# A change to a kernel

A Trainium2 kernel in Tile for eight cores. Each change is traced through the code before it is run; then its result is given, and at the end why.

## The reference

~~~python
import jax, jax.numpy as jnp
from jax import lax
import numpy as np
D_MODEL = 1024
BATCH = 1
SEQ = 256
DEPTH = 1
D_MIX = D_MODEL
ATTN_HEADS = 8
HEAD_DIM = 64
D_ATTN = ATTN_HEADS * HEAD_DIM
CONV_GROUPS = 8
D_CONV = D_MIX - D_ATTN
CONV_WIDTH = 3
IDX_HEADS = 8
IDX_DIM = 64
MAX_TOPK = 256
Q_BLOCK = 128
PEER_HEADS = 8
PEER_KEYS = 128
PEER_EXPERTS = PEER_KEYS * PEER_KEYS
PEER_HALF = 128
PEER_QDIM = 2 * PEER_HALF
PEER_TOPK = 16
EPS = 1e-6
SPLITS = [D_ATTN, D_ATTN, D_ATTN, D_CONV, D_CONV, D_CONV, IDX_HEADS * IDX_DIM, IDX_DIM, IDX_HEADS]
D_IN = sum(SPLITS)
kernel_name = "hybrid_dsa_shortconv_peer_block"
def rms_norm(x, w):
    xf = x.astype(jnp.float32)
    y = xf * lax.rsqrt(jnp.mean(xf * xf, axis=-1, keepdims=True) + EPS)
    return (y * w.astype(jnp.float32)).astype(x.dtype)
def _gather_rows(t, idx):
    return jax.vmap(lambda tb, ib: tb[ib])(t, idx)
def dsa_attention(q, k, v, iq, ik, iw):
    B, L = q.shape[0], q.shape[1]
    topk = min(MAX_TOPK, L // 4)
    n_blocks = L // Q_BLOCK
    s_pos = jnp.arange(L)
    att_scale = HEAD_DIM ** -0.5
    idx_scale = (IDX_DIM ** -0.5) * (IDX_HEADS ** -0.5)
    def block_fn(blk):
        start = blk * Q_BLOCK
        qb = lax.dynamic_slice_in_dim(q, start, Q_BLOCK, axis=1)
        iqb = lax.dynamic_slice_in_dim(iq, start, Q_BLOCK, axis=1)
        iwb = lax.dynamic_slice_in_dim(iw, start, Q_BLOCK, axis=1)
        t_pos = start + jnp.arange(Q_BLOCK)
        rel = jax.nn.relu(jnp.einsum('bqhd,bsd->bqhs', iqb, ik).astype(jnp.float32))
        score = jnp.einsum('bqhs,bqh->bqs', rel, iwb.astype(jnp.float32)) * idx_scale
        causal = s_pos[None, None, :] <= t_pos[None, :, None]
        score = jnp.where(causal, score, -jnp.inf)
        _, sel = lax.top_k(score, topk)
        k_sel = _gather_rows(k, sel)
        v_sel = _gather_rows(v, sel)
        logits = jnp.einsum('bqhd,bqkhd->bhqk', qb, k_sel).astype(jnp.float32) * att_scale
        valid = (sel <= t_pos[None, :, None])[:, None, :, :]
        logits = jnp.where(valid, logits, -jnp.inf)
        p = jax.nn.softmax(logits, axis=-1).astype(v.dtype)
        o = jnp.einsum('bhqk,bqkhd->bqhd', p, v_sel)
        return o.reshape(B, Q_BLOCK, ATTN_HEADS * HEAD_DIM)
    out = lax.map(block_fn, jnp.arange(n_blocks))
    return out.transpose(1, 0, 2, 3).reshape(B, L, ATTN_HEADS * HEAD_DIM)
def short_conv(b_gate, c_gate, xc, conv_w, conv_b):
    L = xc.shape[1]
    u = c_gate * xc
    up = jnp.pad(u, ((0, 0), (CONV_WIDTH - 1, 0), (0, 0)))
    y = conv_b
    for j in range(CONV_WIDTH):
        y = y + conv_w[j] * up[:, j:j + L]
    return b_gate * y
def peer_ffn(h, peer_wq, peer_subkeys, peer_u, peer_v):
    B, L, D = h.shape
    n_blocks = L // Q_BLOCK
    hb_all = h.reshape(B, n_blocks, Q_BLOCK, D).transpose(1, 0, 2, 3)
    def block_fn(hb):
        q = (hb @ peer_wq).reshape(B, Q_BLOCK, PEER_HEADS, 2, PEER_HALF)
        s = jnp.einsum('bqhpd,hpnd->bqhpn', q, peer_subkeys).astype(jnp.float32)
        vals, idx = lax.top_k(s, PEER_TOPK)
        combo = vals[..., 0, :, None] + vals[..., 1, None, :]
        ids = idx[..., 0, :, None] * PEER_KEYS + idx[..., 1, None, :]
        combo = combo.reshape(B, Q_BLOCK, PEER_HEADS, PEER_TOPK * PEER_TOPK)
        ids = ids.reshape(B, Q_BLOCK, PEER_HEADS, PEER_TOPK * PEER_TOPK)
        top_s, pos = lax.top_k(combo, PEER_TOPK)
        expert = jnp.take_along_axis(ids, pos, axis=-1)
        g = jax.nn.softmax(top_s, axis=-1).astype(hb.dtype)
        u_sel = peer_u[expert]
        a = jax.nn.gelu(jnp.einsum('bqhkd,bqd->bqhk', u_sel, hb))
        v_sel = peer_v[expert]
        return jnp.einsum('bqhk,bqhkd->bqd', g * a, v_sel)
    out = lax.map(block_fn, hb_all)
    return out.transpose(1, 0, 2, 3).reshape(B, L, D)
def setup_float32(seed: int = 0) -> dict:
    key = jax.random.key(0)
    ks = jax.random.split(key, 20)
    f32 = jnp.float32
    nrm = lambda k, shape, s: jax.random.normal(k, shape, f32) * s
    return {
        "x": nrm(ks[0], (BATCH, SEQ, D_MODEL), 1.0),
        "c": nrm(ks[1], (BATCH, D_MODEL), 1.0),
        "norm1_w": 1.0 + nrm(ks[2], (D_MODEL,), 0.02),
        "norm2_w": 1.0 + nrm(ks[3], (D_MODEL,), 0.02),
        "w_ada": nrm(ks[4], (D_MODEL, 6 * D_MODEL), D_MODEL ** -0.5),
        "b_ada": nrm(ks[5], (6 * D_MODEL,), 0.02),
        "w_in": nrm(ks[6], (D_MODEL, D_IN), D_MODEL ** -0.5),
        "q_norm_w": 1.0 + nrm(ks[7], (HEAD_DIM,), 0.02),
        "k_norm_w": 1.0 + nrm(ks[8], (HEAD_DIM,), 0.02),
        "conv_w": nrm(ks[9], (CONV_WIDTH, D_CONV), CONV_WIDTH ** -0.5),
        "conv_b": nrm(ks[10], (D_CONV,), 0.01),
        "attn_out_norm_w": 1.0 + nrm(ks[11], (D_ATTN,), 0.02),
        "conv_out_norm_w": 1.0 + nrm(ks[12], (D_CONV,), 0.02),
        "w_out": nrm(ks[13], (D_MIX, D_MODEL), D_MIX ** -0.5),
        "peer_wq": nrm(ks[14], (D_MODEL, PEER_HEADS * PEER_QDIM), D_MODEL ** -0.5),
        "peer_subkeys": nrm(ks[15], (PEER_HEADS, 2, PEER_KEYS, PEER_HALF), PEER_HALF ** -0.5),
        "peer_u": nrm(ks[16], (PEER_EXPERTS, D_MODEL), D_MODEL ** -0.5),
        "peer_v": nrm(ks[17], (PEER_EXPERTS, D_MODEL), PEER_HEADS ** -0.5),
    }
def reference_float32(x, c, norm1_w, norm2_w, w_ada, b_ada, w_in, q_norm_w, k_norm_w,
              conv_w, conv_b, attn_out_norm_w, conv_out_norm_w, w_out,
              peer_wq, peer_subkeys, peer_u, peer_v):
    B, L, _ = x.shape
    mod = jax.nn.silu(c) @ w_ada + b_ada
    shift1, scale1, gate1, shift2, scale2, gate2 = [m[:, None, :] for m in jnp.split(mod, 6, axis=-1)]
    for _ in range(DEPTH):
        h = rms_norm(x, norm1_w) * (1.0 + scale1) + shift1
        proj = h @ w_in
        offs = np.cumsum(SPLITS)[:-1].tolist()
        q, k, v, cb, cc, cx, iq, ik, iw = jnp.split(proj, offs, axis=-1)
        q = rms_norm(q.reshape(B, L, ATTN_HEADS, HEAD_DIM), q_norm_w)
        k = rms_norm(k.reshape(B, L, ATTN_HEADS, HEAD_DIM), k_norm_w)
        v = v.reshape(B, L, ATTN_HEADS, HEAD_DIM)
        iq = iq.reshape(B, L, IDX_HEADS, IDX_DIM)
        y_attn = dsa_attention(q, k, v, iq, ik, iw)
        y_conv = short_conv(cb, cc, cx, conv_w, conv_b)
        y_mix = jnp.concatenate([rms_norm(y_attn, attn_out_norm_w),
                                 rms_norm(y_conv, conv_out_norm_w)], axis=-1)
        x = x + gate1 * (y_mix @ w_out)
        h2 = rms_norm(x, norm2_w) * (1.0 + scale2) + shift2
        x = x + gate2 * peer_ffn(h2, peer_wq, peer_subkeys, peer_u, peer_v)
    return x
_drawn_inputs = setup_float32
def setup_float32(seed=0):
    import zlib
    import numpy as np
    out = dict(_drawn_inputs(seed))
    spreads = {}
    factors = {'norm2_w': 10.736,
     'q_norm_w': 8.0,
     'k_norm_w': 8.0,
     'conv_b': 8.0,
     'attn_out_norm_w': 12.183,
     'conv_out_norm_w': 13.36}
    for name, (base, spread) in spreads.items():
        noise = np.random.default_rng([zlib.crc32(name.encode()), seed]).standard_normal(out[name].shape)
        drawn = base * np.exp(spread * noise) if base else spread * noise
        out[name] = __import__('jax').numpy.asarray(drawn.astype(out[name].dtype))
    for name, factor in factors.items():
        out[name] = (out[name] * factor).astype(out[name].dtype)
    return out
def setup_inputs():
    return {k: jnp.asarray(v).astype(jnp.bfloat16) for k, v in setup_float32(0).items()}
def reference(**inputs):
    out = reference_float32(**{k: v.astype(jnp.float32) for k, v in inputs.items()})
    return jax.tree.map(lambda v: v.astype(jnp.bfloat16), out)
~~~

## The kernel

This version passes the check below. Parts that the changes do not touch are left out, as marked.

~~~python
import numpy as np
import concourse.bass as bass
from concourse import mybir
ALL = ("core_a", "core_b", "hbm")
BF = mybir.dt.bfloat16
F32 = mybir.dt.float32
OP = mybir.AluOpType
AF = mybir.ActivationFunctionType
AX = mybir.AxisListType
ET = mybir.EngineType
GROUPS = [list(range(8))]
EPS = 1e-6
NEG = -1e30
def input_shard_spec():
    return {
        "c": (None, ALL),
        "w_ada": (ALL, None),
        "conv_w": (None, ALL),
        "conv_b": (ALL,),
        "peer_subkeys": (ALL, None, None, None),
        "peer_u": (ALL, None),
        "peer_v": (ALL, None),
    }
def kernel(tc, ins, outs):
    with tc.manual_schedule(engines={ET.PE, ET.Activation, ET.DVE, ET.SP}):
        body(tc, ins, outs)
def body(tc, ins, outs):
    nc = tc.nc
    V, S, P, PE, SY = nc.vector, nc.scalar, nc.gpsimd, nc.tensor, nc.sync
    def bc(ap, axis, n):
        a = ap.unsqueeze(axis)
        shp = list(a.shape)
        shp[axis] = n
        return a.to_broadcast(shp)
    def gate(inst, dep):
        tc.add_manual_dep(
            inst.ins,
            dep.ins.name,
            mybir.DependencyInfo(mybir.DependencyClass.Sync, mybir.DependencyReason.DATA),
            reason="pace the loads",
        )
    def dperm(ap, k):
        return ap.rearrange("p (m k) -> p k m", k=8)[:, k]
    def exchange(stream, outs_, moves, shared_ins=()):
        with tc.collective(
            replica_groups=GROUPS, shared_outs=outs_, shared_ins=list(shared_ins), sems=1, stream=stream
        ) as cc:
            (recv,) = cc.sems
            total = 0
            start = len(nc.cur_bb.bb.instructions)
            for o, i, kw in moves:
                total += cc.remote_dma_broadcast_einops(o, i, remote_sem=recv, **kw)
            triggers = [i for i in nc.cur_bb.bb.instructions[start:] if isinstance(i, mybir.InstRemoteDMABroadcastHostgenTriggerAnt)]
            extra = dict(acquire_for_writing=list(shared_ins)) if shared_ins else {}
            cc.wait_inc(recv, total, acquire=outs_, **extra)
        return triggers[-1]
    with (
        tc.sbuf_pool(name="sb", bufs=1) as sb,
        tc.sbuf_pool(name="ur", bufs=4) as urp,
# ... lines 60 to 62 left out
    ):
        pools = [sb]
        def t(shape, dt, name, tag=None):
            kw = {"tag": tag} if tag else {}
            return pools[-1].tile(shape, dt, name=name, **kw)
        early = tc.sbuf_pool(name="early", bufs=1)
        ep = early.__enter__()
        def te(shape, dt, name):
            return ep.tile(shape, dt, name=name)
        def mm_ps(name):
            return psm.tile([128, 512], F32, name=name, tag="mm")
        def ac_ps(name):
            return psv.tile([128, 512], F32, name=name, tag="acc")
        def tp_ps(name):
            return pst.tile([128, 1024], BF, name=name, tag="tp")
        c_sb = t([128, 1], BF, "c_sb")
        SY.dma_start(out=c_sb[:], in_=ins["c"][0, :].rearrange("(p o) -> p o", o=1))
        x_sb = te([128, 2, 1024], BF, "x_sb")
        for n in range(2):
            SY.dma_start(out=x_sb[:, n, :], in_=ins["x"][0][128 * n : 128 * n + 128, :])
        wada = te([128, 6144], BF, "wada")
        SY.dma_start(out=wada[:, 0:2048], in_=ins["w_ada"][:, 0:2048])
        vec = t([56, 128], BF, "vec")
        SY.dma_start(out=vec[0:48, :], in_=ins["b_ada"][:].rearrange("(k p) -> k p", p=128))
        SY.dma_start(out=vec[48:56, :], in_=ins["norm1_w"][:].rearrange("(k p) -> k p", p=128))
        pid = SY.partition_id()
        win = ins["w_in"]
        wt = te([128, 8, 520], BF, "wt")
        IQ, IK, Q, K, CC, CB, CX, VV, IW = 0, 64, 128, 192, 256, 320, 384, 448, 512
        def dyn_cols(dst, base, n):
            return SY.dma_start(
                out=wt[:, :, dst : dst + n],
                in_=win[:, bass.ds(pid * n + base, n)].rearrange("(k p) c -> p k c", p=128),
            )
        dyn_cols(IQ, 3072, 64)
        SY.dma_start(out=wt[:, :, IK : IK + 64], in_=win[:, 3584:3648].rearrange("(k p) c -> p k c", p=128))
        dyn_cols(IW, 3648, 1)
        d_q = dyn_cols(Q, 0, 64)
# ... lines 101 to 106 left out
        sk = t([128, 2, 128], BF, "sk")
        SY.dma_start(out=sk[:], in_=ins["peer_subkeys"][0].rearrange("h n m -> n h m"))
        SY.dma_start(out=wq[:], in_=ins["peer_wq"][:, bass.ds(pid * 256, 256)].rearrange("(k p) c -> p k c", p=128))
        causal = np.where(np.arange(256)[None, :] <= np.arange(256)[:, None], 0.0, NEG).astype(np.float32)
        table = np.full((8, 64, 128), NEG, np.float32)
# ... lines 112 to 116 left out
        cneg = t([64, 128], F32, "cneg")
        SY.dma_start(out=cneg[:], in_=causal_d[bass.ds(pid * 64, 64), :])
        ve2 = t([21, 128], BF, "ve2")
        V.memset(ve2[:], 0.0)
        SY.dma_start(out=wada[:, 2048:3840], in_=ins["w_ada"][:, 2048:3840])
        x_own = t([32, 1024], BF, "x_own")
        for q in range(2):
            SY.dma_start(out=x_own[16 * q : 16 * q + 16, :], in_=ins["x"][0][bass.ds(pid * 16 + 128 * q, 16), :])
        d_w2 = SY.dma_start(out=wada[:, 3840:6144], in_=ins["w_ada"][:, 3840:6144])
        wo = sb.tile([128, 8, 1024], BF, name="wo", tag="wo")
        SY.dma_start(out=wo[:, 4:7, :], in_=ins["w_out"][512:896, :].rearrange("(k p) d -> p k d", p=128))
# ... lines 128 to 130 left out
        u_sb = [urp.tile([128, 4, 1024], BF, name=f"u_sb{g}", tag="u") for g in range(4)]
        def load_u(g):
            if g:
# ... lines 134 to 141 left out
                ][0]
            return SY.dma_start(
                out=u_sb[g // 2][:, 2 * (g % 2) : 2 * (g % 2) + 2],
                in_=ins["peer_u"][256 * g : 256 * g + 256, :].rearrange("(i j) d -> j i d", j=128),
            )
        d_u = [load_u(g) for g in range(8)]
        d_v = [
            SY.dma_start(
                out=v_sb[:, 4 * g : 4 * g + 4, :],
                in_=ins["peer_v"][512 * g : 512 * g + 512, :].rearrange("(i j) d -> j i d", j=128),
            )
            for g in range(4)
# ... lines 154 to 158 left out
        S.preload_act_table_set("natural_log_exp_and_others")
        idf = t([128, 128], F32, "idf")
        P.memset(idf[:], 0.0)
        P.affine_select(
            out=idf[:], in_=idf[:], compare_op=OP.not_equal, fill=1.0, base=0, pattern=[[-1, 128]], channel_multiplier=1
        )
        qa = t([128, 1280], BF, "qa")
        qb = t([64, 1280], BF, "qb")
        V.memset(qa[:], 0.0)
        V.memset(qb[:], 0.0)
        mneg = t([64, 128], BF, "mneg")
        zer = te([128, 256], BF, "zer")
        V.memset(zer[:], 0.0)
        eps_t = t([128, 1], F32, "eps_t")
        V.memset(eps_t[:], EPS)
        onesb = t([128, 128], BF, "onesb")
        V.memset(onesb[:], 1.0)
        blk64 = t([128, 128], F32, "blk64")
        V.memset(blk64[:], 0.0)
        V.memset(blk64[0:64, 0:64], 1.0 / 64)
        V.memset(blk64[64:128, 64:128], 1.0 / 64)
        up = te([64, 258], BF, "up")
        V.memset(up[:, 0:2], 0.0)
        sco = t([64, 128], F32, "sco")
        V.memset(sco[:], 0.0)
        def rsqrt(out, in_, scale):
            S.activation(out, in_, AF.Ln, bias=eps_t[0 : out.shape[0]], scale=scale)
            S.activation(out, out, AF.Exp, scale=-0.5)
        def warm(n):
            ps = ac_ps(f"warm{len(warmed)}")
            warmed.append(0)
            for _ in range(n):
                PE.matmul(ps[:, 0:256], lhsT=zer[:, 0:128], rhs=zer[:], start=True, stop=True)
        warmed = []
        idb = t([128, 128], BF, "idb")
        V.tensor_copy(idb[:], idf[:])
        th = t([128, 1], F32, "th")
        silu = t([128, 1], F32, "silu")
        shl = t([128, 2], BF, "shl")
        V.tensor_scalar(out=th[:], in0=c_sb[:], scalar1=-1.0, scalar2=80.0, op0=OP.mult, op1=OP.min)
        S.activation(th[:], th[:], AF.Exp)
        V.tensor_scalar_add(th[:], th[:], 1.0)
        V.reciprocal(th[:], th[:])
        V.tensor_mul(silu[:], th[:], c_sb[:])
        V.tensor_copy(shl[:, 0:1], silu[:])
        V.tensor_sub(shl[:, 1:2], silu[:], shl[:, 0:1])
        def mod_mm(b0, n, name):
            ps = ac_ps("modps" + name)
            for b in range(n):
                PE.matmul(
                    ps[:, 2 * b : 2 * b + 2], lhsT=wada[:, (b0 + b) * 128 : (b0 + b + 1) * 128], rhs=shl[:], start=True, stop=True
                )
            return ps
        def mod_send(ps, n, name, stream):
            part = t([128, n], F32, "modp" + name)
            last = V.tensor_reduce(
                out=part[:], in_=ps[:, 0 : 2 * n].rearrange("p (b two) -> p b two", two=2), axis=AX.X, op=OP.add
            )
            allp = t([128, 8, n], F32, "moda" + name)
            exchange(stream, [allp[:]], [(allp[:], part[:], dict(repeat="R p f -> S p R f"))])
            return allp, last
        def mod_sum(allp, b0, n, name):
            res = t([128, n], F32, "mod" + name)
            V.tensor_reduce(out=res[:], in_=allp[:].rearrange("p r b -> p b r"), axis=AX.X, op=OP.add)
            V.tensor_add(res[:], res[:], vT[:, b0 : b0 + n])
            return res
        warm(18)
        ss = t([128, 2], F32, "ss")
        sqj = te([128, 2, 1024], BF, "sqj")
        rr = t([128, 2], F32, "rr")
        dg = te([128, 2, 2, 128], BF, "dg")
        vps = tp_ps("vps")
        PE.transpose(vps[:, 0:56], vec[:], idb[0:56, 0:56])
        vT = t([128, 56], F32, "vT")
        m1ps = mod_mm(0, 16, "1")
        def diag(n):
            rsqrt(rr[:, n : n + 1], ss[:, n : n + 1], 1.0 / 1024)
            V.tensor_scalar_mul(dg[:, n, 0, :], idf[:], rr[:, n : n + 1])
            V.scalar_tensor_tensor(
                out=dg[:, n, 1, :], in0=idf[:], scalar=rr[:, n : n + 1], in1=dg[:, n, 0, :], op0=OP.mult, op1=OP.subtract
            )
        S.activation(sqj[:, 0, :], x_sb[:, 0, :], AF.Square, accum_out=ss[:, 0:1])
        V.scalar_tensor_tensor(
            out=sqj[:, 1, :], in0=x_sb[:, 1, :], scalar=1.0, in1=x_sb[:, 1, :], op0=OP.mult, op1=OP.mult, accum_out=ss[:, 1:2]
        )
        diag(0)
        m1all, m1last = mod_send(m1ps, 16, "1", "mod1")
        gate(d_q, m1last)
        P.dma_start(out=ve2[0:8, :], in_=ins["norm2_w"][:].rearrange("(k p) -> k p", p=128))
        P.dma_start(out=ve2[8:12, :], in_=ins["attn_out_norm_w"][:].rearrange("(k p) -> k p", p=128))
        P.dma_start(out=ve2[12:16, :], in_=ins["conv_out_norm_w"][:].rearrange("(k p) -> k p", p=128))
        P.dma_start(out=ve2[16:19, 0:64], in_=ins["conv_w"][:, :])
        P.dma_start(out=ve2[19:20, 0:64], in_=ins["conv_b"][:].rearrange("(o p) -> o p", o=1))
        P.dma_start(out=ve2[20:21, 0:64], in_=ins["q_norm_w"][:].rearrange("(o p) -> o p", o=1))
        P.dma_start(out=ve2[20:21, 64:128], in_=ins["k_norm_w"][:].rearrange("(o p) -> o p", o=1))
        diag(1)
        V.tensor_copy(vT[:], vps[:, 0:56])
        xps = [mm_ps(f"xps{b}") for b in range(4)]
        for n in range(2):
            for k in range(8):
                o = xps[k // 2][:, 256 * (k % 2) + 128 * n : 256 * (k % 2) + 128 * n + 128]
                for e in range(2):
                    PE.matmul(
                        o, lhsT=x_sb[:, n, 128 * k : 128 * k + 128], rhs=dg[:, n, e, :], start=(e == 0), stop=(e == 1)
                    )
        mod1 = mod_sum(m1all, 0, 16, "1")
        a1 = t([128, 8], F32, "a1")
        V.scalar_tensor_tensor(out=a1[:], in0=mod1[:, 8:16], scalar=1.0, in1=vT[:, 48:56], op0=OP.add, op1=OP.mult)
        hh = te([128, 8, 258], BF, "hh")
        hl = te([128, 8, 256], BF, "hl")
        warm(3)
        V.tensor_copy(hh[:, :, 256], mod1[:, 0:8])
        V.tensor_sub(hh[:, :, 257], mod1[:, 0:8], hh[:, :, 256])
        iwp = pst.tile([128, 512], F32, name="iwp", tag="tp")
        for e in range(2):
            for k in range(8):
                PE.matmul(
                    iwp[:, 2:3],
                    lhsT=hh[:, k, 256 + e : 257 + e].to_broadcast([128, 128]),
                    rhs=wt[:, k, IW : IW + 1],
                    start=(e == 0 and k == 0),
                    stop=(e == 1 and k == 7),
                )
        p1 = ac_ps("p1")
        wps_ = ac_ps("wps_")
        def dummy(n):
            for _ in range(n):
                PE.matmul(wps_[:, 0:256], lhsT=zer[:, 0:128], rhs=zer[:], start=True, stop=True)
        def h_low(k):
            PE.matmul(p1[:, 0:256], lhsT=wt[:, k, IQ : IQ + 128], rhs=hl[:, k, :], start=False, stop=(k == 7))
            dummy(1)
        order = (0, 2, 4, 6, 1, 3, 5, 7)
        for j, k in enumerate(order):
            xk = xps[k // 2][:, 256 * (k % 2) : 256 * (k % 2) + 256]
            S.activation(hh[:, k, 0:256], xk, AF.Identity, scale=a1[:, k : k + 1])
            V.scalar_tensor_tensor(
                out=hl[:, k, :], in0=xk, scalar=a1[:, k : k + 1], in1=hh[:, k, 0:256], op0=OP.mult, op1=OP.subtract
            )
            PE.matmul(p1[:, 0:258], lhsT=wt[:, k, IQ : IQ + 128], rhs=hh[:, k, :], start=(j == 0), stop=False)
            if j:
                h_low(order[j - 1])
        h_low(7)
        for n in range(2):
            for e, src in enumerate((hh, hl)):
                for k in range(8):
                    PE.matmul(
                        iwp[:, n : n + 1],
                        lhsT=src[:, k, 128 * n : 128 * n + 128],
                        rhs=wt[:, k, IW : IW + 1],
                        start=(e == 0 and k == 0),
                        stop=(e == 1 and k == 7),
                    )
        dummy(5)
        hi = te([128, 256], BF, "hi")
        lo = te([128, 256], BF, "lo")
        ikh = te([64, 256], BF, "ikh")
        ikl = te([64, 256], BF, "ikl")
        def bias_of(ps, m, name):
            b_ = t([m, 1], F32, name)
            V.tensor_reduce(out=b_[:], in_=ps[0:m, 256:258], axis=AX.X, op=OP.add)
            return b_
        b1 = bias_of(p1, 128, "b1")
        S.activation(hi[:], p1[:, 0:256], AF.Identity, bias=b1[:])
        V.scalar_tensor_tensor(out=lo[:], in0=p1[:, 0:256], scalar=b1[:], in1=hi[:], op0=OP.add, op1=OP.subtract)
        S.copy(ikh[:], hi[64:128, :])
        V.tensor_copy(ikl[:], lo[64:128, :])
        iw = t([128, 3], F32, "iw")
        V.tensor_copy(iw[:], iwp[:, 0:3])
        V.tensor_scalar_add(iw[:, 0:2], iw[:, 0:2], iw[:, 2:3])
        def proj_pass(ps, col, m, src, start, stop):
            w = 258 if src is hh else 256
            for k in range(8):
                PE.matmul(
                    ps[0:m, 0:w], lhsT=wt[:, k, col : col + m], rhs=src[:, k, :], start=(start and k == 0), stop=(stop and k == 7)
                )
        scs = te([128, 384], F32, "scs")
        prods = ((hi, ikh), (lo, ikh), (hi, ikl))
        for n in range(2):
# ... lines 337 to 343 left out
            V.tensor_scalar(
                out=scs[:, off : off + w], in0=scp[:, 0:w], scalar1=0.0, scalar2=iw[:, n : n + 1], op0=OP.max, op1=OP.mult
            )
        rsum = dict(reduce="R (S p) f -> S p f", op=OP.add)
        exchange(
            "score",
            [sco[:]],
# ... lines 351 to 380 left out
        for n in range(2):
            for e in range(2):
                for k in range(8):
                    PE.matmul(
                        vp[:, 64 * n : 64 * n + 64],
                        lhsT=hh[:, k, 128 * n : 128 * n + 128] if e == 0 else hh[:, k, 256:257].to_broadcast([128, 128]),
                        rhs=wt[:, k, VV : VV + 64],
                        start=(e == 0 and k == 0),
                        stop=(e == 1 and k == 7),
# ... lines 390 to 397 left out
        qkl = te([128, 256], BF, "qkl")
        v_own = te([128, 2, 64], BF, "v_own")
        cc_sb = te([64, 256], F32, "cc_sb")
        cb_sb = te([64, 256], F32, "cb_sb")
        rsqrt(rn[:], msq[:, 0:256], 1.0)
        kall = t([128, 8, 256], BF, "kall", tag="kall")
        vall = t([128, 8, 128], BF, "vall")
        ycv = t([128, 9, 32], F32, "ycv")
        def qv(tile_):
            return tile_.rearrange("p (q s t) -> p q s t", q=2, s=8)
        a2a = dict(rearrange="R p q S t -> S p R q t")
        gath = dict(repeat="R p f -> S p R f")
        def qd(ap):
            return ap.rearrange("p r (q t) -> p r q t", q=2)
        def spread(ap):
            return ap.rearrange("p (r x) -> p r x", x=160)[:, :, 0:32].rearrange("p r (q t) -> p r q t", q=2)
        def send_qk():
            exchange(
                "qk",
                [kall[:], qa[:], qb[:]],
                [
                    (spread(qa[0:64]), qv(qkh[0:64, :]), a2a),
                    (spread(qa[64:128]), qv(qkh[0:64, :]), a2a),
                    (kall[0:64], qkh[64:128, :], gath),
                    (spread(qb[:]), qv(qkl[0:64, :]), a2a),
                    (kall[64:128], qkl[64:128, :], gath),
                ],
            )
        cps = mm_ps("cps")
        yc = te([64, 256], F32, "yc")
        cy_sb = te([64, 256], F32, "cy_sb")
        bs = {}
        cx_sb = te([64, 256], F32, "cx_sb")
        def step_b3():
            bs[3] = bias_of(p3, 128, "b3")
            S.activation(cc_sb[:], p3[0:64, 0:256], AF.Identity, bias=bs[3][0:64])
        def step_qkn():
            b4 = bias_of(p4, 64, "b4")
            V.scalar_tensor_tensor(out=qkn[:], in0=qkb[:], scalar=vB[:, 20:21], in1=rn[:], op0=OP.mult, op1=OP.mult)
            S.activation(cx_sb[:], p4[0:64, 0:256], AF.Identity, bias=b4[:])
            P.tensor_mul(up[:, 2:258], cx_sb[:], cc_sb[:])
            S.copy(qkh[:], qkn[:])
            S.copy(skT[:], skp[:, 0:256].rearrange("p (h n) -> p h n", h=2))
            S.activation(cb_sb[:], p3[64:128, 0:256], AF.Identity, bias=bs[3][64:128])
            S.copy(xo[:], xops[:, 0:256].rearrange("p (d t) -> p d t", d=8))
            S.copy(v_own[:].rearrange("p n c -> p (n c)"), vp[:, 0:128])
        def step_qkl():
            V.tensor_sub(qkl[:], qkn[:], qkh[:])
            send_qk()
        def step_up():
            for j in range(3):
                PE.matmul(cps[0:64, 0:256], lhsT=dw[:, j, :], rhs=up[:, j : j + 256], start=(j == 0), stop=(j == 2))
            S.activation(cy_sb[:], cps[0:64, 0:256], AF.Identity, bias=vB[0:64, 19:20])
            wq_transposes()
        def step_yc():
            yc_last = P.tensor_mul(yc[:], cy_sb[:], cb_sb[:])
            exchange(
                "vc",
                [ycv[:]],
                [
                    (qd(ycv[0:64, 1:9]), qv(yc[:]), a2a),
                    (qd(ycv[64:128, 0:8]), qv(yc[:]), a2a),
                ],
            )
            gate(d_wo0, yc_last)
        skT = t([128, 2, 128], BF, "skT")
        wqT = [sb.tile([128, 1024], BF, name=f"wqT{h}", tag=f"lr{h}") for h in range(2)]
# ... lines 465 to 467 left out
        keep_ps = mm_ps("keep")
        def keep(n):
            for _ in range(n):
                PE.matmul(keep_ps[:, 0:256], lhsT=zer[:, 0:128], rhs=zer[:], start=True, stop=True)
        def wq_transposes():
            for h in range(2):
                wp_ = tp_ps(f"wqp{h}")
                for k in range(8):
                    PE.transpose(wp_[:, 128 * k : 128 * k + 128], wq[:, k, 128 * h : 128 * h + 128], idb[:])
                S.copy(wqT[h][:], wp_[:])
        wqk = t([128, 8, 256], BF, "wqk")
        wqkps = {}
        def wqk_mm(k2):
            ps = mm_ps(f"wqkp{k2}")
            for kk in range(2):
                k = 2 * k2 + kk
                for h in range(2):
                    PE.matmul(
                        ps[:, 256 * kk + 128 * h : 256 * kk + 128 * h + 128],
                        lhsT=dperm(wqT[h][:], k),
                        rhs=skT[:, h, :],
                        start=True,
                        stop=True,
                    )
            wqkps[k2] = ps
        def wqk_copy(k2):
            S.copy(wqk[:, 2 * k2 : 2 * k2 + 2, :], wqkps[k2][:].rearrange("p (k n) -> p k n", k=2))
# ... lines 495 to 500 left out
        for j in range(3):
            V.tensor_scalar_mul(dw[:, j, :], idf[0:64, 0:64], vB[0:64, 16 + j : 17 + j])
        V.tensor_add(sc[:], sco[:], cneg[:])
        cur = sc[:]
        for r in range(8):
            V.max(out=m8[:, 8 * r : 8 * r + 8], in_=cur)
            if r < 7:
                nxt = scw[:, r % 2, :]
                V.match_replace(out=nxt, in_to_replace=m8[:, 8 * r : 8 * r + 8], in_values=cur, imm_value=-3e38)
                cur = nxt
            if r == 1:
                step_b3()
            if r == 2:
                step_qkn()
                keep(3)
                m2ps = mod_mm(16, 32, "2")
                step_up()
            if r == 3:
                step_qkl()
            if r == 5:
                m2all, m2_last = mod_send(m2ps, 32, "2", "mod2")
                gate(d_wo, m2_last)
                exchange("va", [vall[:]], [(vall[:], v_own[:].rearrange("p n c -> p (n c)"), gath)])
                step_yc()
        mb = t([64, 64], F32, "mb")
        mc = t([64, 64], F32, "mc")
        tau = t([64, 1], F32, "tau")
        for a in range(2):
            V.tensor_copy(mb[32 * a : 32 * a + 32], m8[32 - 32 * a : 64 - 32 * a, :])
        V.scalar_tensor_tensor(out=mc[:], in0=m8[:], scalar=-1e29, in1=mb[:, ::-1], op0=OP.max, op1=OP.max)
        V.tensor_reduce(out=tau[:], in_=mc[:], axis=AX.X, op=OP.min)
        V.tensor_scalar(out=mneg[:], in0=sc[:], scalar1=tau[:], scalar2=NEG, op0=OP.is_lt, op1=OP.mult)
        keep(2)
        lg = [ac_ps(f"lg{h}") for h in range(2)]
        for h in range(8):
            a, g = h // 4, h % 4
            w = slice(160 * h - 32 * g, 160 * h - 32 * g + 128)
            PE.matmul(lg[a][:, 0:256], lhsT=qa[:, w], rhs=kall[:, h, :], start=(g == 0), stop=False, skip_group_check=True)
        for h in range(8):
            a, g = h // 4, h % 4
            w = slice(160 * h - 32 * g, 160 * h - 32 * g + 128)
            PE.matmul(lg[a][:, 0:256], lhsT=qb[:, w], rhs=kall[0:64, h, :], start=False, stop=False, skip_group_check=True)
        def out_sums(sq, name):
            ps = mm_ps("os" + name)
            for m in range(4):
                PE.matmul(ps[:, 0:32], lhsT=onesb[:], rhs=sq[:, m, :], start=(m == 0), stop=(m == 3))
            return ps
        def out_proj(yw, k0, name):
            ps = mm_ps("op" + name)
            for d in range(8):
                for m in range(4):
                    PE.matmul(
                        ps[:, 32 * d : 32 * d + 32],
                        lhsT=wo[:, k0 + m, 128 * d : 128 * d + 128],
                        rhs=yw[:, m, :],
                        start=(m == 0),
                        stop=(m == 3),
                    )
            return ps
        ycs = ycv[:, 1:9, :].rearrange("p (m two) t -> p m two t", two=2)[:, :, 0, :]
        ywc = t([128, 4, 32], BF, "ywc")
        sqc = t([128, 4, 32], BF, "sqc")
        P.tensor_tensor(out=sqc[:], in0=ycs, in1=ycs, op=OP.mult)
        P.tensor_tensor(out=ywc[:], in0=ycs, in1=bc(vB[:, 12:16], 2, 32), op=OP.mult)
        early.__exit__(None, None, None)
        late = tc.sbuf_pool(name="late", bufs=1, reuse_waits="tile")
# ... lines 567 to 570 left out
        def u_pe(i):
            up_ = psv.tile([128, 1024], BF, name=f"ups{i}", tag="acc")
            for k in range(8):
                PE.transpose(up_[:, 128 * k : 128 * k + 128], dperm(u_sb[0][:, i, :], k), idb[:])
            for e in range(2):
                S.copy(
                    uT[:, :, 128 * i : 128 * i + 128, e],
                    up_[:].rearrange("p (k two e) -> p k two e", k=4, two=2)[:, :, e],
                )
        def u_dve(i):
            src = u_sb[i // 4][:, i % 4, :].bitcast(F32)
            return V.transpose(
                out=uTf[:, :, 128 * i : 128 * i + 128].rearrange("p k (b e) -> p b k e", b=4),
                in_=src.rearrange("p (b i k) -> p b k i", b=4, k=4),
            )
        mod2 = mod_sum(m2all, 16, 32, "2")
        g1b = bc(mod2[:, 0:8], 2, 32)
        a2 = t([128, 8], F32, "a2")
        V.scalar_tensor_tensor(out=a2[:], in0=mod2[:, 16:24], scalar=1.0, in1=vB[:, 0:8], op0=OP.add, op1=OP.mult)
        nmx = t([128, 2], F32, "nmx")
        pr = t([128, 2, 256], BF, "pr")
        zz = t([128, 2], F32, "zz")
        for h in range(2):
            for a in range(2):
                PE.matmul(
                    lg[h][:, 128 * a : 128 * a + 128],
                    lhsT=rep[:, a].rearrange("p g t -> p (g t)"),
                    rhs=mneg[:],
                    start=False,
                    stop=True,
                    skip_group_check=True,
                )
            V.tensor_reduce(out=nmx[:, h : h + 1], in_=lg[h][:, 0:256], axis=AX.X, op=OP.max, negate=True)
            S.activation(pr[:, h, :], lg[h][:, 0:256], AF.Exp, bias=nmx[:, h : h + 1], accum_out=zz[:, h : h + 1])
        osc = out_sums(sqc, "c")
        opc = out_proj(ywc, 4, "c")
        rc = t([128, 32], F32, "rc")
        rsqrt(rc[:], osc[:, 0:32], 1.0 / 512)
        pt = t([128, 4, 128], BF, "pt")
        ptps = []
        for h in range(2):
            V.reciprocal(zz[:, h : h + 1], zz[:, h : h + 1])
            V.tensor_scalar_mul(pr[:, h, :], pr[:, h, :], zz[:, h : h + 1])
            ptp = tp_ps(f"ptp{h}")
            for s in range(2):
                PE.transpose(ptp[:, 128 * s : 128 * s + 128], pr[:, h, 128 * s : 128 * s + 128], idb[:])
            ptps.append(ptp)
        V.tensor_copy(pt[:, 0:2], ptps[0][:, 0:256].rearrange("p (a b) -> p a b", a=2))
        S.copy(pt[:, 2:4], ptps[1][:, 0:256].rearrange("p (a b) -> p a b", a=2))
        def rg_mul(r_, name):
            rg = t([128, 8, 32], F32, "rg" + name)
            V.tensor_tensor(out=rg[:], in0=g1b, in1=bc(r_[:], 1, 8), op=OP.mult)
            return rg
        def op_mul(ps, rg, name):
            s_ = t([128, 8, 32], F32, "ops" + name)
            V.tensor_tensor(out=s_[:], in0=ps[:, 0:256].rearrange("p (d t) -> p d t", d=8), in1=rg[:], op=OP.mult)
            return s_
        rgc = rg_mul(rc, "c")
        oc = op_mul(opc, rgc, "c")
        ywa = t([128, 4, 32], BF, "ywa")
        sqa = t([128, 4, 32], BF, "sqa")
        for a in range(2):
            yps = ac_ps(f"yps{a}")
            for h in range(4 * a, 4 * a + 4):
                hp = 64 * (h % 2)
                hc = 32 * (h // 2 - 2 * a)
                for s in range(2):
                    PE.matmul(
                        yps[hp : hp + 64, hc : hc + 32],
                        lhsT=vall[:, h, 64 * s : 64 * s + 64],
                        rhs=pt[:, 2 * a + s, 32 * (h % 4) : 32 * (h % 4) + 32],
                        start=(s == 0),
# ... lines 643 to 645 left out
            ypv = yps[:, 0:64].rearrange("p (m t) -> p m t", m=2)
            S.activation(sqa[:, 2 * a : 2 * a + 2], ypv, AF.Square)
            V.tensor_tensor(
                out=ywa[:, 2 * a : 2 * a + 2], in0=ypv, in1=bc(vB[:, 8 + 2 * a : 10 + 2 * a], 2, 32), op=OP.mult
            )
        x1c = t([128, 8, 32], F32, "x1c")
        V.tensor_tensor(out=x1c[:], in0=xo[:], in1=oc[:], op=OP.add)
        osa = out_sums(sqa, "a")
        opa = out_proj(ywa, 0, "a")
        ra = t([128, 32], F32, "ra")
        rsqrt(ra[:], osa[:, 0:32], 1.0 / 512)
        rga = rg_mul(ra, "a")
        oa = op_mul(opa, rga, "a")
        for k2 in range(4):
            wqk_mm(k2)
        wqk_copy(0)
        xg = t([128, 8, 32], F32, "xg")
        x1 = xg[:, :, 0:32]
        V.tensor_tensor(out=x1, in0=oa[:], in1=x1c[:], op=OP.add)
        sq2 = t([128, 8, 32], BF, "sq2")
        S.activation(sq2[:], x1, AF.Square)
        ps2 = mm_ps("ps2")
        for d in range(8):
            PE.matmul(ps2[:, 0:32], lhsT=onesb[:], rhs=sq2[:, d, :], start=(d == 0), stop=(d == 7))
        x1a = t([128, 8, 32], F32, "x1a", tag="x1a")
        V.tensor_tensor(out=x1a[:], in0=x1, in1=bc(a2[:], 2, 32), op=OP.mult)
        r2 = t([128, 32], F32, "r2")
        rsqrt(r2[:], ps2[:, 0:32], 1.0 / 1024)
        V.tensor_tensor(out=x1a[:], in0=x1a[:], in1=bc(r2[:], 1, 8), op=OP.mult)
        h2o = t([128, 256], BF, "h2o")
        h2_last = V.tensor_tensor(
            out=h2o[:].rearrange("p (d t) -> p d t", d=8), in0=x1a[:], in1=bc(mod2[:, 8:16], 2, 32), op=OP.add
        )
        exchange(
            "h2",
            [h2[:]],
            [
# ... lines 683 to 685 left out
        )
        exchange("x1", [xr[:]], [(xr[:], xg[:], dict(rearrange="R p S f -> S p R f"))])
        h2v = h2[:].rearrange("p k r t -> p k (r t)")
        for k2 in range(1, 4):
# ... lines 690 to 696 left out
        g2all = sb.tile([128, 1024], F32, name="g2all", tag="kall")
        g2ps = [mm_ps(f"g2p{e}") for e in range(2)]
        for d in range(8):
            PE.matmul(
                g2ps[d // 4][:, 128 * (d % 4) : 128 * (d % 4) + 128],
                lhsT=mod2[:, 24 + d : 25 + d].to_broadcast([128, 128]),
                rhs=idf[:],
                start=True,
                stop=True,
            )
        for e in range(2):
            S.copy(g2all[:, 512 * e : 512 * e + 512], g2ps[e][:])
        wrb = urp.tile([128, 2, 8, 256], BF, name="wrb", tag="u")
        wr = [wrb[:, q] for q in range(2)]
        tailb = urp.tile([128, 4096], BF, name="tailb", tag="u")
        miscb = urp.tile([128, 4096], BF, name="miscb", tag="u")
        wxb = urp.tile([128, 2, 2048], BF, name="wxb", tag="u")
# ... lines 714 to 719 left out
        gw = sb.tile([128, 2, 16, 256], BF, name="gw", tag="wo")
# ... lines 721 to 740 left out
        def a_gelu(b):
            return S.activation(gt[:, 2 * b : 2 * b + 2, :], aps[b][:].rearrange("p (i t) -> p i t", i=2), AF.Gelu_apprx_tanh)
        rt_ = [{}, {}]
        def one_hot(q, r, h):
            d, s = rt_[q], s_sb[q]
            dst = d["rsrc"][:, r, :] if h == 0 else d["lsrc"][:, 4 + r, :]
            P.tensor_scalar(
                out=dst,
                in0=s[:, h, :],
                scalar1=d["st"][:, h, r : r + 1],
                scalar2=d["e8"][:, h, r : r + 1],
                op0=OP.is_equal,
                op1=OP.mult,
            )
# ... lines 755 to 827 left out
        def w_mm(q, b, eng):
            sl = slice(64 * q, 64 * q + 64)
            if b == 0:
                wxs[q] = wxb[:, q].rearrange("p (s i e) -> p s i e", s=8, i=16)
            wps = mm_ps(f"wps{q}_{b}")
            for e in range(4):
                PE.matmul(
                    wps[:, 128 * e : 128 * e + 128], lhsT=lt[sl, 4 * b + e, :], rhs=rt[sl, 4 * b + e, :], start=True, stop=True
                )
            src = wps[:].rearrange("j (e s i) -> j s i e", e=4, s=8)
            dst = wxs[q][:, :, :, 4 * b : 4 * b + 4]
            return V.tensor_copy(dst, src) if eng is V else S.copy(dst, src)
        def w_send(q):
            return exchange(
                f"wx{q}",
                [wr[q]],
                [(wr[q], wxs[q].rearrange("j s i e -> j s (i e)"), dict(rearrange="R j S f -> S j R f"))],
            )
# ... lines 846 to 884 left out
        def gate_mul(q):
            wg = gw[:, 1, :, 128 * q : 128 * q + 128]
            wrv = wr[q].rearrange("j r (i e) -> j i r e", i=16)
            gtv = gt[:, :, 128 * q : 128 * q + 128].rearrange("j i (r e) -> j i r e", r=8)
            wgv = wg.rearrange("j i (h r e) -> j h i r e", h=2, r=4)
            for b in range(4):
                isl = slice(4 * b, 4 * b + 4)
                for h in range(2):
                    V.tensor_tensor(out=wgv[:, h, isl], in0=wrv[:, isl, h::2], in1=gtv[:, isl, h::2], op=OP.mult)
        def v_mm(q, half, i0=0, i1=16):
            wg = gw[:, 1, :, 128 * q : 128 * q + 128]
            if i0 == 0:
                accs[q, half] = ac_ps(f"acc{q}_{half}")
            acc = accs[q, half]
            for i in range(i0, i1):
                rhs = v_sb[:, i, :].rearrange("p (s h f) -> p h s f", s=8, h=2)[:, half]
                PE.matmul(acc[:].rearrange("p (s f) -> p s f", s=8), lhsT=wg[:, i, :], rhs=rhs, start=(i == 0), stop=(i == 15))
        outf = [tailb[:, 1024 * q : 1024 * q + 1024].rearrange("p (r h d) -> p r h d", r=8, h=2) for q in range(2)]
        g2v = g2all[:].rearrange("p (s h f) -> p h s f", s=8, h=2)
        def part_of(q, half):
            poff = 512 * (2 * q + half)
            return miscb[:, poff : poff + 512].rearrange("p (s f) -> p s f", s=8)
        def send_part(q, half):
            part = part_of(q, half)
            off = 2048 + 512 * (2 * q + half)
            prs = tailb[:, off : off + 512].rearrange("p (r d) -> p r d", r=8)
            exchange(f"out{q}{half}", [prs], [(prs, part, dict(rearrange="R p S f -> S p R f"))])
            return prs
        def v_out(q, half):
            acc = accs[q, half][:].rearrange("p (s f) -> p s f", s=8)
            V.tensor_tensor(out=part_of(q, half), in0=acc, in1=g2v[:, half], op=OP.mult)
            return send_part(q, half)
        def v_last(q, half):
            wg = gw[:, 1, :, 128 * q : 128 * q + 128]
            part = part_of(q, half)
            for c in range(2):
                cs = slice(4 * c, 4 * c + 4)
                acc = ac_ps("accl0") if c == 0 else mm_ps("accl1")
                av = acc[:, 0:256].rearrange("p (s f) -> p s f", s=4)
                for i in range(16):
                    rhs = v_sb[:, i, :].rearrange("p (s h f) -> p h s f", s=8, h=2)[:, half, cs]
                    PE.matmul(av, lhsT=wg[:, i, :], rhs=rhs, start=(i == 0), stop=(i == 15))
                V.tensor_tensor(out=part[:, cs], in0=av, in1=g2v[:, half, cs], op=OP.mult)
            return send_part(q, half)
# ... lines 929 to 943 left out
        def store(q):
            SY.dma_start(
                out=outs[0][0].rearrange("(h g a) d -> g h a d", h=2, g=2)[q],
                in_=outf[q].rearrange("p r h d -> p (r h d)"),
            )
# ... lines 949 to 975 left out
~~~

## The check

Each version is built for the chip and then run in the instruction-level simulator with its race detector on. The run must end, and the outputs must be finite and agree with the reference within bounds. A version can fail by a data race, a semaphore race, a deadlock, NaN or inf, wrong values, a read of memory that it has not written, or a refusal by the build. The simulator fills memory that was never written with NaN and refuses most reads of bytes that still belong to an earlier tile. Tile gives a tile its slot at its first write; tiles of one tag take their slots in the order in which the code first writes them, while other ready work may be reordered; a deadlock over slots is found when the kernel is built.

## Change 1, to the kernel above

~~~diff
--- before.py
+++ after.py
@@ -79,12 +79,12 @@
         SY.dma_start(out=c_sb[:], in_=ins["c"][0, :].rearrange("(p o) -> p o", o=1))
         x_sb = te([128, 2, 1024], BF, "x_sb")
         for n in range(2):
-            SY.dma_start(out=x_sb[:, n, :], in_=ins["x"][0][128 * n : 128 * n + 128, :])
+            S.dma_start(out=x_sb[:, n, :], in_=ins["x"][0][128 * n : 128 * n + 128, :])
         wada = te([128, 6144], BF, "wada")
         SY.dma_start(out=wada[:, 0:2048], in_=ins["w_ada"][:, 0:2048])
         vec = t([56, 128], BF, "vec")
-        SY.dma_start(out=vec[0:48, :], in_=ins["b_ada"][:].rearrange("(k p) -> k p", p=128))
-        SY.dma_start(out=vec[48:56, :], in_=ins["norm1_w"][:].rearrange("(k p) -> k p", p=128))
+        P.dma_start(out=vec[0:48, :], in_=ins["b_ada"][:].rearrange("(k p) -> k p", p=128))
+        P.dma_start(out=vec[48:56, :], in_=ins["norm1_w"][:].rearrange("(k p) -> k p", p=128))
         pid = SY.partition_id()
         win = ins["w_in"]
         wt = te([128, 8, 520], BF, "wt")
@@ -172,7 +172,7 @@
         eps_t = t([128, 1], F32, "eps_t")
         V.memset(eps_t[:], EPS)
         onesb = t([128, 128], BF, "onesb")
-        V.memset(onesb[:], 1.0)
+        V.memset(onesb[:], 1.0 / 512)
         blk64 = t([128, 128], F32, "blk64")
         V.memset(blk64[:], 0.0)
         V.memset(blk64[0:64, 0:64], 1.0 / 64)
@@ -192,6 +192,9 @@
         warmed = []
         idb = t([128, 128], BF, "idb")
         V.tensor_copy(idb[:], idf[:])
+        eighth = te([16, 32], BF, "eighth")
+        V.memset(eighth[:], 0.0)
+        V.tensor_scalar_mul(eighth[:].rearrange("p (b two) -> p b two", two=2)[:, :, 0], idf[0:16, 0:16], 0.125)
         th = t([128, 1], F32, "th")
         silu = t([128, 1], F32, "silu")
         shl = t([128, 2], BF, "shl")
@@ -202,11 +205,11 @@
         V.tensor_mul(silu[:], th[:], c_sb[:])
         V.tensor_copy(shl[:, 0:1], silu[:])
         V.tensor_sub(shl[:, 1:2], silu[:], shl[:, 0:1])
-        def mod_mm(b0, n, name):
+        def mod_mm(b0, n, name, stop=True):
             ps = ac_ps("modps" + name)
             for b in range(n):
                 PE.matmul(
-                    ps[:, 2 * b : 2 * b + 2], lhsT=wada[:, (b0 + b) * 128 : (b0 + b + 1) * 128], rhs=shl[:], start=True, stop=True
+                    ps[:, 2 * b : 2 * b + 2], lhsT=wada[:, (b0 + b) * 128 : (b0 + b + 1) * 128], rhs=shl[:], start=True, stop=stop, skip_group_check=not stop
                 )
             return ps
         def mod_send(ps, n, name, stream):
@@ -220,7 +223,8 @@
         def mod_sum(allp, b0, n, name):
             res = t([128, n], F32, "mod" + name)
             V.tensor_reduce(out=res[:], in_=allp[:].rearrange("p r b -> p b r"), axis=AX.X, op=OP.add)
-            V.tensor_add(res[:], res[:], vT[:, b0 : b0 + n])
+            if b0:
+                V.tensor_add(res[:], res[:], vT[:, b0 : b0 + n])
             return res
         warm(18)
         ss = t([128, 2], F32, "ss")
@@ -230,18 +234,22 @@
         vps = tp_ps("vps")
         PE.transpose(vps[:, 0:56], vec[:], idb[0:56, 0:56])
         vT = t([128, 56], F32, "vT")
-        m1ps = mod_mm(0, 16, "1")
-        def diag(n):
-            rsqrt(rr[:, n : n + 1], ss[:, n : n + 1], 1.0 / 1024)
-            V.tensor_scalar_mul(dg[:, n, 0, :], idf[:], rr[:, n : n + 1])
+        m1ps = mod_mm(0, 16, "1", False)
+        PE.matmul(m1ps[:, 0:32], lhsT=vec[0:16, :], rhs=eighth[:], start=False, stop=True, skip_group_check=True)
+        def diag_hi(n):
+            S.activation(dg[:, n, 0, :], idf[:], AF.Copy, scale=rr[:, n : n + 1])
+        def diag_lo(n):
             V.scalar_tensor_tensor(
                 out=dg[:, n, 1, :], in0=idf[:], scalar=rr[:, n : n + 1], in1=dg[:, n, 0, :], op0=OP.mult, op1=OP.subtract
             )
-        S.activation(sqj[:, 0, :], x_sb[:, 0, :], AF.Square, accum_out=ss[:, 0:1])
+        S.activation(sqj[:, 0, :], x_sb[:, 0, :], AF.Square, scale=1.0 / 32, accum_out=ss[:, 0:1])
         V.scalar_tensor_tensor(
-            out=sqj[:, 1, :], in0=x_sb[:, 1, :], scalar=1.0, in1=x_sb[:, 1, :], op0=OP.mult, op1=OP.mult, accum_out=ss[:, 1:2]
+            out=sqj[:, 1, :], in0=x_sb[:, 1, :], scalar=1.0 / 1024, in1=x_sb[:, 1, :], op0=OP.mult, op1=OP.mult, accum_out=ss[:, 1:2]
         )
-        diag(0)
+        for n in range(2):
+            rsqrt(rr[:, n : n + 1], ss[:, n : n + 1], 1.0)
+            diag_hi(n)
+            diag_lo(n)
         m1all, m1last = mod_send(m1ps, 16, "1", "mod1")
         gate(d_q, m1last)
         P.dma_start(out=ve2[0:8, :], in_=ins["norm2_w"][:].rearrange("(k p) -> k p", p=128))
@@ -251,7 +259,6 @@
         P.dma_start(out=ve2[19:20, 0:64], in_=ins["conv_b"][:].rearrange("(o p) -> o p", o=1))
         P.dma_start(out=ve2[20:21, 0:64], in_=ins["q_norm_w"][:].rearrange("(o p) -> o p", o=1))
         P.dma_start(out=ve2[20:21, 64:128], in_=ins["k_norm_w"][:].rearrange("(o p) -> o p", o=1))
-        diag(1)
         V.tensor_copy(vT[:], vps[:, 0:56])
         xps = [mm_ps(f"xps{b}") for b in range(4)]
         for n in range(2):
@@ -279,6 +286,10 @@
                     start=(e == 0 and k == 0),
                     stop=(e == 1 and k == 7),
                 )
+        for k in range(8):
+            PE.matmul(iwp[:, 4:6], lhsT=wt[:, k, IQ : IQ + 128], rhs=hh[:, k, 256:258], start=(k == 0), stop=(k == 7))
+        b1 = t([128, 1], F32, "b1")
+        V.tensor_reduce(out=b1[:], in_=iwp[:, 4:6], axis=AX.X, op=OP.add)
         p1 = ac_ps("p1")
         wps_ = ac_ps("wps_")
         def dummy(n):
@@ -294,7 +305,7 @@
             V.scalar_tensor_tensor(
                 out=hl[:, k, :], in0=xk, scalar=a1[:, k : k + 1], in1=hh[:, k, 0:256], op0=OP.mult, op1=OP.subtract
             )
-            PE.matmul(p1[:, 0:258], lhsT=wt[:, k, IQ : IQ + 128], rhs=hh[:, k, :], start=(j == 0), stop=False)
+            PE.matmul(p1[:, 0:256], lhsT=wt[:, k, IQ : IQ + 128], rhs=hh[:, k, 0:256], start=(j == 0), stop=False)
             if j:
                 h_low(order[j - 1])
         h_low(7)
@@ -317,7 +328,6 @@
             b_ = t([m, 1], F32, name)
             V.tensor_reduce(out=b_[:], in_=ps[0:m, 256:258], axis=AX.X, op=OP.add)
             return b_
-        b1 = bias_of(p1, 128, "b1")
         S.activation(hi[:], p1[:, 0:256], AF.Identity, bias=b1[:])
         V.scalar_tensor_tensor(out=lo[:], in0=p1[:, 0:256], scalar=b1[:], in1=hi[:], op0=OP.add, op1=OP.subtract)
         S.copy(ikh[:], hi[64:128, :])
@@ -411,8 +421,9 @@
             return ap.rearrange("p r (q t) -> p r q t", q=2)
         def spread(ap):
             return ap.rearrange("p (r x) -> p r x", x=160)[:, :, 0:32].rearrange("p r (q t) -> p r q t", q=2)
+        qk_trigger = []
         def send_qk():
-            exchange(
+            qk_trigger.append(exchange(
                 "qk",
                 [kall[:], qa[:], qb[:]],
                 [
@@ -422,7 +433,7 @@
                     (spread(qb[:]), qv(qkl[0:64, :]), a2a),
                     (kall[64:128], qkl[64:128, :], gath),
                 ],
-            )
+            ))
         cps = mm_ps("cps")
         yc = te([64, 256], F32, "yc")
         cy_sb = te([64, 256], F32, "cy_sb")
@@ -512,7 +523,6 @@
                 step_b3()
             if r == 2:
                 step_qkn()
-                keep(3)
                 m2ps = mod_mm(16, 32, "2")
                 step_up()
             if r == 3:
@@ -520,7 +530,8 @@
             if r == 5:
                 m2all, m2_last = mod_send(m2ps, 32, "2", "mod2")
                 gate(d_wo, m2_last)
-                exchange("va", [vall[:]], [(vall[:], v_own[:].rearrange("p n c -> p (n c)"), gath)])
+                with tc.issue_after(qk_trigger[0]):
+                    exchange("va", [vall[:]], [(vall[:], v_own[:].rearrange("p n c -> p (n c)"), gath)])
                 step_yc()
         mb = t([64, 64], F32, "mb")
         mc = t([64, 64], F32, "mc")
@@ -530,7 +541,6 @@
         V.scalar_tensor_tensor(out=mc[:], in0=m8[:], scalar=-1e29, in1=mb[:, ::-1], op0=OP.max, op1=OP.max)
         V.tensor_reduce(out=tau[:], in_=mc[:], axis=AX.X, op=OP.min)
         V.tensor_scalar(out=mneg[:], in0=sc[:], scalar1=tau[:], scalar2=NEG, op0=OP.is_lt, op1=OP.mult)
-        keep(2)
         lg = [ac_ps(f"lg{h}") for h in range(2)]
         for h in range(8):
             a, g = h // 4, h % 4
@@ -605,7 +615,7 @@
         osc = out_sums(sqc, "c")
         opc = out_proj(ywc, 4, "c")
         rc = t([128, 32], F32, "rc")
-        rsqrt(rc[:], osc[:, 0:32], 1.0 / 512)
+        rsqrt(rc[:], osc[:, 0:32], 1.0)
         pt = t([128, 4, 128], BF, "pt")
         ptps = []
         for h in range(2):
@@ -653,7 +663,7 @@
         osa = out_sums(sqa, "a")
         opa = out_proj(ywa, 0, "a")
         ra = t([128, 32], F32, "ra")
-        rsqrt(ra[:], osa[:, 0:32], 1.0 / 512)
+        rsqrt(ra[:], osa[:, 0:32], 1.0)
         rga = rg_mul(ra, "a")
         oa = op_mul(opa, rga, "a")
         for k2 in range(4):
@@ -663,14 +673,14 @@
         x1 = xg[:, :, 0:32]
         V.tensor_tensor(out=x1, in0=oa[:], in1=x1c[:], op=OP.add)
         sq2 = t([128, 8, 32], BF, "sq2")
-        S.activation(sq2[:], x1, AF.Square)
+        S.activation(sq2[:], x1, AF.Square, scale=0.5**0.5)
         ps2 = mm_ps("ps2")
         for d in range(8):
             PE.matmul(ps2[:, 0:32], lhsT=onesb[:], rhs=sq2[:, d, :], start=(d == 0), stop=(d == 7))
         x1a = t([128, 8, 32], F32, "x1a", tag="x1a")
         V.tensor_tensor(out=x1a[:], in0=x1, in1=bc(a2[:], 2, 32), op=OP.mult)
         r2 = t([128, 32], F32, "r2")
-        rsqrt(r2[:], ps2[:, 0:32], 1.0 / 1024)
+        rsqrt(r2[:], ps2[:, 0:32], 1.0)
         V.tensor_tensor(out=x1a[:], in0=x1a[:], in1=bc(r2[:], 1, 8), op=OP.mult)
         h2o = t([128, 256], BF, "h2o")
         h2_last = V.tensor_tensor(
~~~

### Trace

1. The diff, hunk by hunk.
   - `x_sb` loads move from SP to `S.dma_start`. `vec` loads move to `P.dma_start`.
   - `onesb` is filled with 1/512 instead of 1.0.
   - New tile `eighth` [16, 32] bf16 in the early pool: memset, then a strided write from `idf`.
   - `mod_mm` gains `stop`. `mod_sum` skips the `vT` add when `b0` is 0.
   - One new matmul writes `m1ps[:, 0:32]` with `start=False`.
   - `diag` splits into `diag_hi` on ScalarE and `diag_lo` on VectorE. The squares carry the 1/1024.
   - `b1` is computed from a new group in `iwp[:, 4:6]`. `p1` shrinks to 256 columns.
   - `send_qk` keeps its trigger, and the `va` exchange sits under `tc.issue_after`.
   - Two `keep` calls are dropped. The three `rsqrt` scales become 1.0, and `sq2` carries `0.5**0.5`.

2. Loads. `x_sb` is [128, 2, 1024] bf16 and each DMA is a plain copy, which the ACT queue may issue. `vec` rows 0 to 47 and 48 to 55 come through GpSimd as plain copies with no cast. The readers are the transpose `vec[:]` and the new `vec[0:16, :]`. Both accesses name tile `vec`, so Tile makes them wait on the DMAs. Nothing in this hunk depends on which queue carries the bytes.

3. The tile `eighth`. `V.memset(eighth[:], 0.0)` covers all 16 x 32 elements. The view `(b two)` at index 0 is columns 0, 2, ..., 30, and receives `idf[0:16, 0:16] * 0.125`. So `eighth[k, 2k]` is 0.125, exact in bf16, and every other element is 0. `idf` is written by `P.memset` and `P.affine_select` earlier. Growth is 64 bytes per partition, so the space sum is skipped.

4. Intended arithmetic of the bias fold. The matmul gives `out[p, 2b] = vec[b, p] * 0.125` and 0 in odd columns. `b_ada` is not in `input_shard_spec`, so all eight cores hold the same vector, and the reduction over `r` adds eight eighths. `mod_sum(m1all, 0, 16, "1")` then rightly omits `vT[:, 0:16]`; `mod_sum(m2all, 16, 32, "2")` still adds its own. Algebraically the fold is sound, provided that the matmul adds to what `mod_mm` left.

5. Does it add? `m1ps` is a [128, 512] F32 tile: 2048 bytes per partition, exactly one bank. `mod_mm(0, 16, "1", False)` issues 16 matmuls, each with `start=True`, into columns `2 * b : 2 * b + 2`. The Trainium skill's PSUM page states that a matmul flagged as first clears the written-bits of the whole 2 KiB bank on the quadrants it writes, not just its own columns, and leaves the data.
   - b = 0: bits cleared across the bank, columns 0 and 1 written, their bits set.
   - b = 1: the whole bank is cleared again, columns 0 and 1 included; bits are set at 2 and 3.
   - b = 7: only bits 14 and 15 are set afterwards.
   - b = 15: only bits 30 and 31 are set afterwards. Columns 0 to 29 hold correct data with clear bits.

   All 128 output partitions are written each time, so the four quadrants behave alike.

6. The next write is `PE.matmul(m1ps[:, 0:32], lhsT=vec[0:16, :], rhs=eighth[:], start=False, stop=True, skip_group_check=True)`. Per the same page, a matmul without the first flag adds where the bit is set and overwrites where it is clear. So columns 30 and 31 accumulate, while columns 0 to 29 are overwritten: even ones with `b_ada / 8`, odd ones with 0. The partial products of blocks 0 to 14 are lost. The `stop` flag cannot rescue this, since that page says the last flag has no effect on the bits. `skip_group_check` as named silences a check and changes no start flag. Matmuls complete in program order on TensorE, so this order is fixed on every schedule. In the old code the repeated clears were harmless, because nothing later added into that bank.

7. Follow the loss. `mod_send` reduces pairs of columns: for blocks b = 0 to 14, `part[p, b] = b_ada / 8`. After the exchange `mod1[:, b]` is just `b_ada`, without `silu(c) @ w_ada`. Blocks 0 to 7 are `shift1` and 8 to 15 are `scale1`. `w_ada` has spread 1/32 over 1024 inputs, so the missing term is of order 0.5, while `b_ada` has spread 0.02. `a1 = (mod1 + 1) * norm1_w` is therefore near 1 in seven of eight k-blocks, and the shift vanishes in all eight. `h`, the index scores and selection, q, k, v and the convolution all change. Everything stays finite.

8. `diag` and the squares. `scale=1.0 / 32` before Square gives x²/1024; the VectorE form multiplies by 1/1024. `rsqrt(..., 1.0)` then sees the mean, so `EPS` keeps its weight. `diag_hi` reads `rr` as a [128, 1] scale and writes bf16; `diag_lo` subtracts that same tile, so a rounding difference is carried by the low part. Both halves precede the `xps` matmuls.

9. `onesb` at 1/512 is a power of two, exact in bf16. The printed readers are `out_sums` and `ps2`. `out_sums` pairs with `rsqrt` scale 1.0. `sq2` is x²/2, so `ps2` is x²/1024. These agree with the old scales. Readers in left-out lines cannot be told.

10. `b1` from `iwp[:, 4:6]`. The group has one start at k = 0 and finishes before the groups at columns 0 and 1 begin. Is column 2 harmed by the clear? Its group was already complete, and a clear leaves data alone. The `[:, 0:3]` copy of `iwp` still finds it. `hh[:, :, 256:258]` is written by the two VectorE lines above. `p1[:, 256:258]` loses its only printed reader along with its writer. `b1` is [128, 1], the same shape as before.

11. `qk_trigger[0]` is filled by `step_qkl` at r = 3 and read at r = 5. `issue_after` adds only an ordering edge on the trigger's engine, in the direction the code already takes, so no cycle shows.

12. Weighing. The other hunks close on printed lines. The fold in steps 5 and 6 loses 15 of 16 modulation blocks on every schedule, with no NaN, unwritten read or unordered access. The forecast is a run that ends with finite but wrong outputs, far outside a bf16 tolerance. The remaining doubt is whether the simulator clears the bits over the whole bank as the chip does.

Verdict before the run: it gives wrong values (chance of passing: 8 in 100).

### Result

The version gave wrong values.

~~~text
AssertionError: relative error 1.233337e+00 > 2e-2
assert 1.2333372370745734 < 0.02
~~~

## Trying a fix

Steps 5 and 6 found this: the relative error of 1.233337 against the bound 2e-2 is the folded `b_ada / 8` replacing blocks 0 to 14 of `m1ps`. Only `b == 0` may start the bank in `mod_mm(0, 16, "1", False)`; later blocks then overwrite their unset columns and keep every bit.

~~~diff
--- before.py
+++ after.py
@@ -210,5 +210,5 @@
             for b in range(n):
                 PE.matmul(
-                    ps[:, 2 * b : 2 * b + 2], lhsT=wada[:, (b0 + b) * 128 : (b0 + b + 1) * 128], rhs=shl[:], start=True, stop=stop, skip_group_check=not stop
+                    ps[:, 2 * b : 2 * b + 2], lhsT=wada[:, (b0 + b) * 128 : (b0 + b + 1) * 128], rhs=shl[:], start=(stop or b == 0), stop=stop, skip_group_check=not stop
                 )
             return ps
~~~

After `b == 0` clears the bank, each block sets the bits of its own two columns, so all of columns 0 to 31 are set when the `eighth` matmul adds to them. The second call still starts every block. No tile, space or semaphore count changes. The remaining risks are a check that objects to `start=False` on columns not yet started, although `skip_group_check` covers these matmuls, and a left-out reader of `onesb` or `vT` that the first error hid. Chance of passing: 90 in 100.

The patched version passed the check.

The run confirms the cause: one changed start flag brings the outputs within bounds; the patched version was not run on a chip. The patch cures the fault and gives up neither overlap nor any part of the change. "Only `b == 0` may start the bank" holds for a fold that comes last: the `eighth` matmul could instead start columns 0 to 31, with all the blocks accumulating. The other hunks passed together, none tested alone.

## Why change 1 failed

By the Trainium skill's PSUM page, a first-flagged matmul clears the written-bits, not the data, of its whole 2 KiB bank in the quadrants it writes, and an unflagged one adds only where a bit is set. Before the change nothing later added into this bank, so the repeated clears did no harm. A chip would be harmed too: the page says such bit mistakes give wrong numbers and no error.

The trace in hindsight. Steps 5 and 6 decided it. Step 7 has one false phrase: "the shift vanishes in all eight". Blocks 0 to 7 keep `b_ada`, of spread 0.02; the `w_ada` term is what they lose. Its count of the scale holds: of blocks 8 to 15, only block 15 survives. Step 1 counts three `rsqrt` scales that become 1.0; the diff changes four, for `rr`, `rc`, `ra` and `r2`.

The open doubt in step 12, whether the simulator clears the bits over the whole bank, is settled in effect: with clears limited to the written columns the fold would have added correctly before the patch. The patched version keeps the 1/512 `onesb`, the rescaled squares, the `issue_after` edge and the separate `b1` group in `iwp[:, 4:6]`, and it passed, so steps 8 to 11 stand as far as the check can tell. Step 9 rightly left open any reader of `onesb` in left-out lines; the pass shows none that breaks the bounds.

To carry over. When a change adds a `start=False` matmul across columns that several earlier `start=True` matmuls filled in one PSUM bank, track which written-bits survive. On each quadrant, they are those set by the last `start=True` matmul anywhere in that bank and by the matmuls after it. The added matmul overwrites every other column that it writes.
